# Hi/lo value operands paired into one wide matmul for the attention-value and GLA products, with a new tile pool tag, resized buffers and a smaller DMA scratch

A Trainium2 kernel in Tile, reviewed for correctness before it was run.

## The reference

~~~python
import math
import jax, jax.numpy as jnp
from jax import lax
import numpy as np
D_MODEL = 1024
BATCH = 1
SEQ = 256
DEPTH = 2
CHUNK = 64
Q_BLOCK = 128
EPS = 1e-6
GLA_HEADS = 4
GLA_DK = 64
GLA_DV = 128
GLA_RANK = 16
GLA_TAU = 16.0
DSA_HEADS = 4
DSA_HD = 128
IDX_HEADS = 8
IDX_HD = 64
TOPK_MAX = 256
DIFF_HEADS = 4
DIFF_HD = 64
BR_W = 512
N_BRANCH = 3
SIZES = [
    GLA_HEADS * GLA_DK, GLA_HEADS * GLA_DK, GLA_HEADS * GLA_DV, GLA_RANK, BR_W,
    DSA_HEADS * DSA_HD, DSA_HEADS * DSA_HD, DSA_HEADS * DSA_HD,
    IDX_HEADS * IDX_HD, IDX_HD, IDX_HEADS, BR_W,
    DIFF_HEADS * 2 * DIFF_HD, DIFF_HEADS * 2 * DIFF_HD, DIFF_HEADS * 2 * DIFF_HD, BR_W,
    N_BRANCH * D_MODEL,
]
N_IN = int(sum(SIZES))
SPLIT_AT = [int(s) for s in np.cumsum(SIZES)[:-1]]
kernel_name = "hybrid_gla_dsa_diff_chunk_causal"
F32 = jnp.float32
def _rms(x, g=None):
    xf = x.astype(F32)
    y = xf * lax.rsqrt(jnp.mean(xf * xf, axis=-1, keepdims=True) + EPS)
    if g is not None:
        y = y * g.astype(F32)
    return y.astype(x.dtype)
def _chunk_visible(start, n_q, n_k):
    pos_q = start + jnp.arange(n_q)
    vis_end = (pos_q // CHUNK + 1) * CHUNK
    return jnp.arange(n_k)[None, :] < vis_end[:, None]
def _to_blocks(a, nb):
    return a.reshape((a.shape[0], nb, Q_BLOCK) + a.shape[2:]).swapaxes(0, 1)
def _gla(q, k, v, a_lr, wa2, ba, norm_g):
    B, T, _ = q.shape
    nc = T // CHUNK
    shp = (B, nc, CHUNK, GLA_HEADS)
    q = q.astype(F32).reshape(shp + (GLA_DK,)) * GLA_DK ** -0.5
    k = k.astype(F32).reshape(shp + (GLA_DK,))
    v = v.astype(F32).reshape(shp + (GLA_DV,))
    log_a = jax.nn.log_sigmoid((a_lr @ wa2 + ba).astype(F32)) / GLA_TAU
    log_a = log_a.reshape(shp + (GLA_DK,))
    cum = jnp.cumsum(log_a, axis=2)
    total = cum[:, :, -1]
    k_dec = k * jnp.exp(total[:, :, None] - cum)
    u = jnp.einsum('bnchk,bnchv->nbhkv', k_dec, v)
    decay = jnp.exp(total).transpose(1, 0, 2, 3)
    def step(S, inp):
        a, uc = inp
        S = a[..., None] * S + uc
        return S, S
    S0 = jnp.zeros((B, GLA_HEADS, GLA_DK, GLA_DV), F32)
    _, states = lax.scan(step, S0, (decay, u))
    o = jnp.einsum('bnchk,nbhkv->bnchv', q, states)
    o = _rms(o, norm_g)
    return o.reshape(B, T, GLA_HEADS * GLA_DV)
def _dsa(q, k, v, iq, ik, iw, qn_g, kn_g):
    B, T, _ = q.shape
    nb = T // Q_BLOCK
    topk = min(TOPK_MAX, T // 4)
    q = _rms(q.reshape(B, T, DSA_HEADS, DSA_HD), qn_g)
    k = _rms(k.reshape(B, T, DSA_HEADS, DSA_HD), kn_g)
    v = v.reshape(B, T, DSA_HEADS, DSA_HD)
    iq = iq.reshape(B, T, IDX_HEADS, IDX_HD)
    iw = iw.astype(F32) * IDX_HEADS ** -0.5
    starts = jnp.arange(nb) * Q_BLOCK
    def one(inp):
        qb, iqb, iwb, start = inp
        allowed = _chunk_visible(start, Q_BLOCK, T)
        dots = jnp.einsum('bqhd,bsd->bqhs', iqb, ik, preferred_element_type=F32) * IDX_HD ** -0.5
        score = jnp.einsum('bqhs,bqh->bqs', jax.nn.relu(dots), iwb)
        score = jnp.where(allowed[None], score, -jnp.inf)
        top_val, top_idx = lax.top_k(score, topk)
        valid = jnp.isfinite(top_val)
        k_sel = jax.vmap(lambda kk, ii: kk[ii])(k, top_idx)
        v_sel = jax.vmap(lambda vv, ii: vv[ii])(v, top_idx)
        logits = jnp.einsum('bqhd,bqshd->bhqs', qb, k_sel, preferred_element_type=F32) * DSA_HD ** -0.5
        logits = jnp.where(valid[:, None], logits, -jnp.inf)
        p = jax.nn.softmax(logits, axis=-1).astype(v.dtype)
        return jnp.einsum('bhqs,bqshd->bqhd', p, v_sel)
    out = lax.map(one, (_to_blocks(q, nb), _to_blocks(iq, nb), _to_blocks(iw, nb), starts))
    return out.swapaxes(0, 1).reshape(B, T, DSA_HEADS * DSA_HD)
def _diff(q, k, v, qn_g, kn_g, lq1, lk1, lq2, lk2, lambda_init):
    B, T, _ = q.shape
    nb = T // Q_BLOCK
    q = _rms(q.reshape(B, T, DIFF_HEADS, 2, DIFF_HD), qn_g)
    k = _rms(k.reshape(B, T, DIFF_HEADS, 2, DIFF_HD), kn_g)
    v = v.reshape(B, T, DIFF_HEADS, 2 * DIFF_HD)
    lam = (jnp.exp(jnp.sum(lq1.astype(F32) * lk1.astype(F32)))
           - jnp.exp(jnp.sum(lq2.astype(F32) * lk2.astype(F32))) + lambda_init)
    starts = jnp.arange(nb) * Q_BLOCK
    def one(inp):
        qb, start = inp
        allowed = _chunk_visible(start, Q_BLOCK, T)
        logits = jnp.einsum('bqhcd,bshcd->bhcqs', qb, k, preferred_element_type=F32) * DIFF_HD ** -0.5
        logits = jnp.where(allowed, logits, -jnp.inf)
        p = jax.nn.softmax(logits, axis=-1)
        attn = (p[:, :, 0] - lam * p[:, :, 1]).astype(v.dtype)
        return jnp.einsum('bhqs,bshd->bqhd', attn, v)
    out = lax.map(one, (_to_blocks(q, nb), starts)).swapaxes(0, 1)
    out = _rms(out) * (1.0 - lambda_init)
    return out.reshape(B, T, DIFF_HEADS * 2 * DIFF_HD)
def setup_inputs(seed: int = 0) -> dict:
    key = jax.random.key(seed)
    ks = jax.random.split(key, 16)
    nrm = jax.random.normal
    L = DEPTH
    return {
        "x": nrm(ks[0], (BATCH, SEQ, D_MODEL), F32),
        "norm_g": 1.0 + 0.02 * nrm(ks[1], (L, D_MODEL), F32),
        "w_in": nrm(ks[2], (L, D_MODEL, N_IN), F32) * D_MODEL ** -0.5,
        "gla_wa2": nrm(ks[3], (L, GLA_RANK, GLA_HEADS * GLA_DK), F32) * GLA_RANK ** -0.5,
        "gla_ba": 1.0 + 0.1 * nrm(ks[4], (L, GLA_HEADS * GLA_DK), F32),
        "gla_norm_g": 1.0 + 0.02 * nrm(ks[5], (L, GLA_DV), F32),
        "dsa_qn_g": 1.0 + 0.02 * nrm(ks[6], (L, DSA_HD), F32),
        "dsa_kn_g": 1.0 + 0.02 * nrm(ks[7], (L, DSA_HD), F32),
        "diff_qn_g": 1.0 + 0.02 * nrm(ks[8], (L, DIFF_HD), F32),
        "diff_kn_g": 1.0 + 0.02 * nrm(ks[9], (L, DIFF_HD), F32),
        "diff_lq1": 0.1 * nrm(ks[10], (L, DIFF_HD), F32),
        "diff_lk1": 0.1 * nrm(ks[11], (L, DIFF_HD), F32),
        "diff_lq2": 0.1 * nrm(ks[12], (L, DIFF_HD), F32),
        "diff_lk2": 0.1 * nrm(ks[13], (L, DIFF_HD), F32),
        "w_br": nrm(ks[14], (L, N_BRANCH, BR_W, D_MODEL), F32) * BR_W ** -0.5,
        "w_out": nrm(ks[15], (L, D_MODEL, D_MODEL), F32) * D_MODEL ** -0.5,
    }
def reference(x, norm_g, w_in, gla_wa2, gla_ba, gla_norm_g, dsa_qn_g, dsa_kn_g, diff_qn_g, diff_kn_g,
              diff_lq1, diff_lk1, diff_lq2, diff_lk2, w_br, w_out):
    B, T, _ = x.shape
    for l in range(DEPTH):
        h = _rms(x, norm_g[l])
        proj = h @ w_in[l]
        (gq, gk, gv, ga, gz, bq, bk, bv, iq, ik, iw, bz,
         cq, ck, cv, cz, gate) = jnp.split(proj, SPLIT_AT, axis=-1)
        lambda_init = 0.8 - 0.6 * math.exp(-0.3 * l)
        y_a = _gla(gq, gk, gv, ga, gla_wa2[l], gla_ba[l], gla_norm_g[l]).astype(x.dtype) * jax.nn.silu(gz)
        y_b = _dsa(bq, bk, bv, iq, ik, iw, dsa_qn_g[l], dsa_kn_g[l]) * jax.nn.silu(bz)
        y_c = _diff(cq, ck, cv, diff_qn_g[l], diff_kn_g[l], diff_lq1[l], diff_lk1[l],
                    diff_lq2[l], diff_lk2[l], lambda_init) * jax.nn.silu(cz)
        g = jax.nn.sigmoid(gate.reshape(B, T, N_BRANCH, D_MODEL))
        merged = (g[:, :, 0] * (y_a @ w_br[l, 0])
                  + g[:, :, 1] * (y_b @ w_br[l, 1])
                  + g[:, :, 2] * (y_c @ w_br[l, 2]))
        x = x + merged @ w_out[l]
    return x
_drawn_inputs = setup_inputs
def setup_inputs(seed=0):
    import zlib
    import numpy as np
    out = dict(_drawn_inputs(seed))
    spreads = {}
    factors = {'gla_norm_g': 5.429,
     'dsa_qn_g': 8.0,
     'dsa_kn_g': 8.0,
     'diff_qn_g': 6.161,
     'diff_kn_g': 6.248,
     'diff_lq1': 3.288,
     'diff_lk1': 4.727,
     'diff_lq2': 8.0,
     'diff_lk2': 8.0}
    for name, (base, spread) in spreads.items():
        noise = np.random.default_rng([zlib.crc32(name.encode()), seed]).standard_normal(out[name].shape)
        drawn = base * np.exp(spread * noise) if base else spread * noise
        out[name] = __import__('jax').numpy.asarray(drawn.astype(out[name].dtype))
    for name, factor in factors.items():
        out[name] = (out[name] * factor).astype(out[name].dtype)
    return out
~~~

## The kernel before

This version passed the check below.

~~~python
import math
from contextlib import ExitStack
import concourse.bass as bass
import concourse.tile as tile
from concourse import mybir
from concourse._compat import with_exitstack
F32 = mybir.dt.float32
F32R = mybir.dt.float32r
BF16 = mybir.dt.bfloat16
AF = mybir.ActivationFunctionType
OP = mybir.AluOpType
AX = mybir.AxisListType.X
PSUM = bass.MemoryType.PSUM
L, T, D, BR = 2, 256, 1024, 512
NB = 3
P = 128
NOSYNC = mybir.DependencyInfo(mybir.DependencyClass.NoSync, mybir.DependencyReason.DATA)
CH = 512
KD8 = D // P
EPS = 1e-6
SMALL = 104
TOPK = 64
HALVES = ((slice(0, 64), slice(64, 128)), (slice(64, 128), slice(0, 64)))
NEG = -1e30
MASKED = -3.0e38
TAKEN = -3.4028234e38
COL = dict(gq=0, gk=256, gv=512, ga=1024, gz=1040, bq=1552, bk=2064, bv=2576, iq=3088, ik=3600,
           iw=3664, bz=3672, cq=4184, ck=4696, cv=5208, cz=5720, gate=6232)
ORDER = ["bq", "cq", "ck", "gate2", "cz", "bk", "cv", "gq", "iq", "bv", "gv", "gz", "bz", "gate0", "gate3",
         "gate4", "br0", "gate5", "gate1", "br1", "out00", "out10", "out01", "out11"]
BRANCHES = (0, 2, 1)
UNIT, NUNIT = {}, 0
for _c in ORDER:
    UNIT[_c] = NUNIT
    NUNIT += 2 * NB if _c.startswith("br") else 2 if _c.startswith("out") else 4
def columns(*widths):
    at, res = 0, {}
    for name, w in widths:
        res[name] = (at, at + w)
        at += w
    return res, at
PK, NPK = columns(("ind", 2), ("qg", L), ("kg", L), ("dqg", L), ("dkg", L), ("glag", L * P))
PT, NPT = columns(("m0", P), ("m1", P), ("lam", L * 4 * 64))
HOLD = 3
MERGE_WAIT = 4
WARM = 10
AHEAD1 = 2
FIRST = 1
Y = dict(sm0=0, qk0=1, qk=3, dsa0=6, dec0=8, diff0=1, gla0=0, att0=3, top=1, blog=2, bpT=11, by=6, clog=4,
         cpT=2, cy=2, za=17, q2=5, st=27, go=9)
BUFS = dict(w2=6, kp=25, w4=6, ev=2, raw=5, wt=6, ahead=21)
@with_exitstack
def trunk(ctx: ExitStack, tc: tile.TileContext, x_in, units, wsmall, eye, pack, ptmp, wa2b, out):
    nc = tc.nc
    V, A, G, TE = nc.vector, nc.scalar, nc.gpsimd, nc.tensor
    cp = ctx.enter_context(tc.tile_pool(name="cp", bufs=1))
    wp = ctx.enter_context(tc.tile_pool(name="wp", bufs=1))
    sp = ctx.enter_context(tc.tile_pool(name="sp", bufs=1))
    pp = ctx.enter_context(tc.tile_pool(name="pp", bufs=4, space=PSUM))
    cnt = [0]
    def nm(s):
        cnt[0] += 1
        return f"{s}_{cnt[0]}"
    def w2(shape, dt=F32, n="w2"):
        return sp.tile(shape, dt, tag="w2", bufs=BUFS["w2"], name=nm(n))
    def ev(shape, dt=F32, n="ev"):
        return sp.tile(shape, dt, tag="ev", bufs=BUFS["ev"], name=nm(n))
    def kp(shape, dt=F32, n="kp"):
        return sp.tile(shape, dt, tag="kp", bufs=BUFS["kp"], name=nm(n))
    def w4(shape, dt=F32, n="w4"):
        return sp.tile(shape, dt, tag="w4", bufs=BUFS["w4"], name=nm(n))
    def tiny(w, n="t"):
        return sp.tile([P, w], F32, tag="tiny", bufs=24, name=nm(n))
    def pj(shape, n="pj"):
        return pp.tile(shape, F32, tag="pj", bufs=4, name=nm(n))
    def at(shape, n="at"):
        return pp.tile(shape, F32, tag="at", bufs=4, name=nm(n))
    half = cp.tile([P, 16], F32, name="half")
    warm = cp.tile([P, 16], F32, name="warm")
    hTh = cp.tile([P, KD8, T], F32R, name="hTh")
    hTl = cp.tile([P, KD8, T], F32R, name="hTl")
    x = cp.tile([P, 2, D], F32, name="x")
    HV = [slice(h * 512, h * 512 + 512) for h in range(2)]
    def xload(t):
        for h in HV:
            nc.sync.dma_start(x[:, t, h], x_in[t * P:(t + 1) * P, h])
    eyeg = cp.tile([P, P + L * KD8], F32, name="eyeg")
    ident, gT = eyeg[:, :P], eyeg[:, P:]
    pk = cp.tile([P, NPK], F32, name="pk")
    wah = cp.tile([P, L, 256], F32R, name="wah")
    wal = cp.tile([P, L, 256], F32R, name="wal")
    def pkc(name, a=0, b=None):
        s, e = PK[name]
        return pk[:, s + a:(e if b is None else s + b)]
    def ptc(pt, name, a=0, b=None):
        s, e = PT[name]
        return pt[:, s + a:(e if b is None else s + b)]
    class Stream:
        def __init__(self):
            self.made, self.splits, self.after = [], [], {}
        def hold(self, j, evac):
            if j < len(self.splits):
                for a, b in zip(self.splits[j], evac):
                    tc.add_manual_dep(a.ins, b.ins.name, NOSYNC, reason="order")
            else:
                self.after[j] = evac
        def need(self, i, ahead=None):
            ahead = BUFS["ahead"] if ahead is None else ahead
            while len(self.made) < min(L * NUNIT, i + 1 + ahead):
                j = len(self.made)
                raw = wp.tile([P, 1024], F32, tag="raw", bufs=BUFS["raw"], name=nm("raw"))
                nc.sync.dma_start(raw, units[j])
                hi = wp.tile([P, 1024], F32R, tag="whi", bufs=BUFS["wt"], name=nm("whi"))
                lo = wp.tile([P, 1024], F32R, tag="wlo", bufs=BUFS["wt"], name=nm("wlo"))
                self.splits.append((A.activation(hi, raw, AF.Copy), V.tensor_sub(lo, raw, hi.bitcast(F32))))
                if j in self.after:
                    self.hold(j, self.after[j])
                self.made.append((hi.rearrange("p (k n) -> p k n", k=2), lo.rearrange("p (k n) -> p k n", k=2)))
            return self.made[i]
    ws = Stream()
    class Flow:
        def __init__(self):
            self.tasks, self.done = [], set()
        def start(self, gen, wait, need=()):
            self.tasks.append([wait, set(need), gen])
        def pump(self):
            for task in list(self.tasks):
                if not task[1] <= self.done:
                    continue
                if task[0] > 0:
                    task[0] -= 1
                    continue
                try:
                    task[0] = next(task[2]) - 1
                except StopIteration:
                    self.tasks.remove(task)
        def until(self, marks):
            while not marks <= self.done:
                self.pump()
    flow = Flow()
    def mm3(ps, lh, ll, rh, rl, first, last):
        TE.matmul(ps, lh, rh, start=first, stop=False)
        TE.matmul(ps, lh, rl, start=False, stop=False)
        TE.matmul(ps, ll, rh, start=False, stop=last)
    def rstd(ss, n, dim):
        v, r = tiny(n, "v"), tiny(n, "r")
        G.tensor_scalar(v, ss, 1.0 / dim, EPS, op0=OP.mult, op1=OP.add)
        G.tensor_tensor(r, v, half[:, :n], op=OP.pow)
        return r
    def split(ps, shape, n, mk=None):
        mk = mk or w2
        hi, lo = mk(shape, F32R, n + "h"), mk(shape, F32R, n + "l")
        A.activation(hi, ps, AF.Copy)
        V.tensor_sub(lo, ps, hi.bitcast(F32))
        return hi, lo
    ss = [cp.tile([P, 2], F32, name=f"ss{t}") for t in range(2)]
    def sumsq(t, hf):
        junk = w2([P, 512], BF16, "junk")
        A.activation(junk, x[:, t, HV[hf]], AF.Square, scale=1.0 / math.sqrt(D), accum_out=ss[t][:, hf:hf + 1])
    def norm_in(l, t):
        v, r = tiny(1, "v"), tiny(1, "r")
        V.scalar_tensor_tensor(v, ss[t][:, 0:1], EPS, ss[t][:, 1:2], op0=OP.add, op1=OP.add)
        G.tensor_tensor(r, v, half[:, :1], op=OP.pow)
        tt = slice(t * P, t * P + P)
        for hf in range(2):
            h = w2([P, 512], F32, "h")
            V.tensor_scalar_mul(h, x[:, t, HV[hf]], r)
            ps = at([P, 4, P], "hps")
            for j in range(4):
                TE.transpose(ps[:, j], h[:, j * P:(j + 1) * P], ident)
            for j in range(4):
                k = 4 * hf + j
                g = gT[:, l * KD8 + k:l * KD8 + k + 1]
                e = (A.activation(hTh[:, k, tt], ps[:, j], AF.Copy, scale=g),
                     V.scalar_tensor_tensor(hTl[:, k, tt], ps[:, j], g, hTh[:, k, tt].bitcast(F32),
                                            op0=OP.mult, op1=OP.subtract))
        if t == 0:
            ws.hold(l * NUNIT + HOLD, e)
    def project(jobs):
        for ps, lhs, u, r, nk, ts in jobs:
            for i in r:
                wh, wl = ws.need(u + i)
                for kk in range(2):
                    k = 2 * i + kk
                    for t in ts:
                        mm3(ps[t], *lhs(k, t), wh[:, kk], wl[:, kk], k == 0, k == nk - 1)
                    flow.pump()
    def hT(k, t):
        return hTh[:, k, t * P:(t + 1) * P], hTl[:, k, t * P:(t + 1) * P]
    def accs(c):
        return [pj([P, CH], c) for _ in range(2)]
    def proj(c, base, nu=4, lhs=hT, u=None):
        ps = accs(c)
        project([(ps, lhs, base + UNIT[c] if u is None else u, range(nu), 2 * nu, (0, 1))])
        return ps
    def proj_first(base):
        p0, p1 = accs(ORDER[0]), accs(ORDER[1])
        u0, u1 = base + UNIT[ORDER[0]], base + UNIT[ORDER[1]]
        project([(p0, hT, u0, range(4), KD8, (0,)), (p1, hT, u1, range(AHEAD1), KD8, (0,)),
                 (p0, hT, u0, range(4), KD8, (1,))])
        yield p0
        project([(p1, hT, u1, range(AHEAD1), KD8, (1,)), (p1, hT, u1, range(AHEAD1, 4), KD8, (0, 1))])
        yield p1
    def headnorm(ps, nh, dh):
        sq = ev([P, CH], F32, "sq")
        A.activation(sq, ps, AF.Square)
        ss = tiny(nh, "ss")
        V.tensor_reduce(ss, sq.rearrange("p (h d) -> p h d", h=nh), axis=AX, op=OP.add)
        r = rstd(ss, nh, dh)
        n = ev([P, CH], F32, "qn")
        V.tensor_tensor(n.rearrange("p (h d) -> p h d", h=nh), ps.rearrange("p (h d) -> p h d", h=nh),
                        r.unsqueeze(2).to_broadcast([P, nh, dh]), op=OP.mult)
        return n
    def transposed(n):
        ps = at([P, 4, P], "qkT")
        for b in range(4):
            TE.transpose(ps[:, b], n[:, b * P:(b + 1) * P], ident)
        return ps
    def qkT(n, gain, hi, lo):
        ps = transposed(n)
        A.activation(hi, ps, AF.Copy, scale=gain)
        V.scalar_tensor_tensor(lo, ps, gain, hi.bitcast(F32), op0=OP.mult, op1=OP.subtract)
    def silu2(ps, n):
        th = ev([P, CH], F32, "th")
        A.activation(th, ps, AF.Tanh, scale=0.5)
        o = kp([P, CH], F32, n)
        V.scalar_tensor_tensor(o, th, 1.0, ps, op0=OP.add, op1=OP.mult)
        return o
    def yT(y):
        ps = at([P, 4, P], "yT")
        for b in range(4):
            TE.transpose(ps[:, b], y[:, b * P:(b + 1) * P], ident)
        return [[a[:, k] for k in range(4)] for a in split(ps, [P, 4, P], "yT", kp)]
    m01 = cp.tile([P, 2, P], F32R, name="m01")
    negi = cp.tile([P, P], BF16, name="negi")
    rowsb = cp.tile([P, P], BF16, name="rowsb")
    colsb = cp.tile([P, T], BF16, name="colsb")
    gains = cp.tile([P, 2 * L], F32, name="gains")
    nlam = cp.tile([P, L], F32, name="nlam")
    def constants():
        nc.sync.dma_start(pk, pack)
        pt = w4([P, NPT], F32, "pt")
        nc.sync.dma_start(pt, ptmp)
        wa = w2([P, L, 256], F32, "wa")
        nc.sync.dma_start(wa, wa2b)
        A.activation(wah, wa, AF.Copy)
        V.tensor_sub(wal, wa, wah.bitcast(F32))
        A.activation(m01[:, 0], ptc(pt, "m0"), AF.Copy)
        A.activation(m01[:, 1], ptc(pt, "m1"), AF.Copy)
        A.activation(negi, ident, AF.Copy, scale=NEG)
        G.memset(rowsb[:, :64], 1.0)
        G.memset(rowsb[:, 64:], 0.0)
        G.memset(colsb[:, :T - 64], 0.0)
        G.memset(colsb[:, T - 64:], NEG)
        V.tensor_scalar_mul(gains[:, :L], pkc("qg"), 1.0 / math.sqrt(128.0))
        V.tensor_scalar_mul(gains[:, L:], pkc("dqg"), 0.125)
        for l in range(L):
            li = 0.8 - 0.6 * math.exp(-0.3 * l)
            e = tiny(2, "lame")
            for i in range(2):
                pr = sp.tile([P, 64], F32, tag="lamp", bufs=2, name=nm("lamp"))
                s = tiny(1, "lams")
                V.tensor_mul(pr, ptc(pt, "lam", (l * 4 + 2 * i) * 64, (l * 4 + 2 * i + 1) * 64),
                             ptc(pt, "lam", (l * 4 + 2 * i + 1) * 64, (l * 4 + 2 * i + 2) * 64))
                V.tensor_reduce(s, pr, axis=AX, op=OP.add)
                A.activation(e[:, i:i + 1], s, AF.Exp)
            d = tiny(1, "lamd")
            V.tensor_sub(d, e[:, 1:2], e[:, 0:1])
            V.tensor_scalar_add(nlam[:, l:l + 1], d, -li)
    idle = w2([P, CH], BF16, "idle")
    V.memset(idle, 0.0)
    ps = pj([P, CH], "idle")
    for _ in range(WARM):
        TE.matmul(ps, idle[:, :P], idle, start=True, stop=True)
    G.memset(half, -0.5)
    A.activation(warm, half, AF.Tanh)
    xload(0)
    nc.sync.dma_start(eyeg, eye)
    for t in range(2):
        for h in range(2):
            sumsq(t, h)
        norm_in(0, t)
        if t == 0:
            ws.need(FIRST, 0)
            xload(1)
    for l in range(L):
        base = l * NUNIT
        li = 0.8 - 0.6 * math.exp(-0.3 * l)
        yTs = {}
        wsh = wp.tile([P, KD8 * SMALL], F32R, tag="wsh", bufs=1, name=nm("wsh"))
        wsl = wp.tile([P, KD8 * SMALL], F32R, tag="wsl", bufs=1, name=nm("wsl"))
        wsh3 = wsh.rearrange("p (k n) -> p k n", k=KD8)
        wsl3 = wsl.rearrange("p (k n) -> p k n", k=KD8)
        bqT = [(kp([P, 4, P], F32R, "bqh"), kp([P, 4, P], F32R, "bql")) for _ in range(2)]
        bkT = (w4([P, 4, T], F32R, "bkh"), w4([P, 4, T], F32R, "bkl"))
        tts = [slice(t * P, t * P + P) for t in range(2)]
        def cq_task(mark, ps, dst):
            n = headnorm(ps, 8, 64)
            yield Y["qk"]
            ps, gain = transposed(n), gains[:, L + l:L + l + 1]
            for c, (own, other) in enumerate(HALVES):
                A.activation(dst[c][own], ps[own], AF.Copy, scale=gain[own])
            for c, (own, other) in enumerate(HALVES):
                V.scalar_tensor_tensor(dst[c][other], ps[own], gain[own], dst[c][own].bitcast(F32),
                                       op0=OP.mult, op1=OP.subtract)
            flow.done.add(mark)
        def ck_task(mark, ps, tt):
            n = headnorm(ps, 8, 64)
            yield Y["qk"]
            ps, gain = transposed(n), pkc("dkg", l, l + 1)
            for c, (own, other) in enumerate(HALVES):
                A.activation(ckT[c][own, :, tt], ps[own], AF.Copy, scale=gain[own])
                V.scalar_tensor_tensor(ckT[2 + c][own, :, tt], ps[own], gain[own], ckT[c][own, :, tt].bitcast(F32),
                                       op0=OP.mult, op1=OP.subtract)
                A.activation(ckT[c][other, :, tt], ps[own], AF.Copy, scale=gain[own])
            flow.done.add(mark)
        def qk_task(mark, ps, nh, dh, gain, hi, lo):
            n = headnorm(ps, nh, dh)
            yield Y["qk"]
            qkT(n, gain, hi, lo)
            flow.done.add(mark)
        smT = (sp.tile([P, T], F32R, tag="smh", bufs=1, name=nm("smh")),
               sp.tile([P, T], F32R, tag="sml", bufs=1, name=nm("sml")))
        ikT = (sp.tile([P, T], F32R, tag="ikh", bufs=1, name=nm("ikh")),
               sp.tile([P, T], F32R, tag="ikl", bufs=1, name=nm("ikl")))
        iws = sp.tile([P, 2, 8], F32, tag="iws", bufs=2, name=nm("iws"))
        def load_small():
            wsr = w4([P, KD8 * SMALL], F32, "wsr")
            nc.sync.dma_start(wsr, wsmall[l])
            A.activation(wsh, wsr, AF.Copy)
            V.tensor_sub(wsl, wsr, wsh.bitcast(F32))
        def small_task():
            G.memset(smT[0][96:P].bitcast(F32), 1.0)
            G.memset(smT[1][96:P].bitcast(F32), 0.0)
            ps = at([SMALL, T], "small")
            for k in range(KD8):
                mm3(ps, wsh3[:, k], wsl3[:, k], hTh[:, k], hTl[:, k], k == 0, k == KD8 - 1)
            sm = w2([P, T], F32, "sm")
            A.activation(sm[:SMALL], ps, AF.Copy)
            A.activation(ikT[0][0:64], ps[0:64], AF.Copy)
            A.activation(ikT[0][64:P], ps[0:64], AF.Copy)
            V.tensor_sub(ikT[1][0:64], ps[0:64], ikT[0][0:64].bitcast(F32))
            A.activation(ikT[1][64:P], ikT[1][0:64].bitcast(F32), AF.Copy)
            A.activation(smT[0][:SMALL], ps, AF.Copy)
            V.tensor_sub(smT[1][:SMALL], ps, smT[0][:SMALL].bitcast(F32))
            yield 3
            tp = at([P, 2, SMALL], "iw")
            for t in range(2):
                TE.transpose(tp[:, t], sm[:SMALL, tts[t]], ident[:SMALL, :SMALL])
            V.tensor_scalar_mul(iws, tp[:, :, 96:104], 0.125 / math.sqrt(8.0))
            flow.done.add("iw")
        def project_T(c):
            for bp in range(2):
                ps = pj([P, 2, T], c)
                for j in range(2):
                    cb = slice((2 * bp + j) * P, (2 * bp + j + 1) * P)
                    for k in range(KD8):
                        wh, wl = ws.need(base + UNIT[c] + k // 2)
                        mm3(ps[:, j], wh[:, k % 2, cb], wl[:, k % 2, cb], hTh[:, k], hTl[:, k], k == 0, k == KD8 - 1)
                        if k % 4 == 3:
                            flow.pump()
                yield ps
        def split_iq(ps):
            even, odd = w2([P, 2, T], F32R, "iqe"), w2([P, 2, T], F32R, "iqo")
            A.activation(even[0:64], ps[0:64], AF.Copy)
            A.activation(odd[64:P], ps[64:P], AF.Copy)
            V.tensor_sub(even[64:P], ps[0:64], even[0:64].bitcast(F32))
            V.tensor_sub(odd[0:64], ps[64:P], odd[64:P].bitcast(F32))
            return even, odd
        def dsa_index(t):
            S = (t + 1) * P
            acc = sp.tile([P, T], F32, tag="acc", bufs=2, name=nm("acc"))
            first = True
            per = CH // S
            for half_ in range(2):
                for b0 in range(0, 4, per):
                    ps = at([P, per, S], "dots")
                    for j in range(per):
                        b = b0 + j
                        q = iqT[b // 2][half_]
                        TE.matmul(ps[:, j], q[:, b % 2, tts[t]], ikT[0][:, :S], start=True, stop=False)
                        TE.matmul(ps[:, j], q[:, b % 2, tts[t]], ikT[1][:, :S], start=False, stop=True)
                    rl = w2([P, per, S], F32, "relu")
                    A.activation(rl, ps, AF.Relu)
                    for j in range(per):
                        h = 2 * (b0 + j) + half_
                        w = iws[:, t, h:h + 1]
                        if first:
                            V.tensor_scalar(acc[:, :S], rl[:, j], w, 0.0, op0=OP.mult, op1=OP.add)
                        else:
                            V.scalar_tensor_tensor(acc[:, :S], rl[:, j], w, acc[:, :S], op0=OP.mult, op1=OP.add)
                        first = False
                    yield 1
            G.memset(acc[0:64, S - 64:S], MASKED)
            work = sp.tile([P, T], F32, tag="work", bufs=2, name=nm("work"))
            src = acc
            for r in range(TOPK // 8):
                m8 = tiny(8, "m8")
                V.max(m8, src[:, :S])
                V.match_replace(work[:, :S], m8, src[:, :S], TAKEN)
                src = work
                yield Y["top"]
            ns = sp.tile([P, T], BF16, tag="ns", bufs=2, name=nm("ns"))
            nf = sp.tile([P, T], BF16, tag="nf", bufs=1, name=nm("nf"))
            V.tensor_tensor(ns[:, :S], work[:, :S], acc[:, :S], op=OP.is_equal)
            V.tensor_scalar(nf[:, :S], acc[:, :S], 0.0, 0.0, op0=OP.mult, op1=OP.not_equal)
            V.tensor_max(ns[:, :S], ns[:, :S], nf[:, :S])
            G.memset(ns[0:64, S - 64:S], 1.0)
            notsel[t] = ns
        def softmax_rows(ps, j, S, p, negm, sums, i):
            A.activation(p, ps[:, j], AF.Exp, bias=negm[:, i:i + 1], accum_out=sums[:, i:i + 1])
        def av(pT, vs, t):
            o = at([P, 4, P], "av")
            for h in range(4):
                hs = slice(h * P, h * P + P)
                for s in range(t + 1):
                    mm3(o[:, h], *pT[h][s], vs[s][0][:, hs], vs[s][1][:, hs], s == 0, s == t)
            return o
        def transposed_probs(pt, h0, per, t, pT):
            ps = at([P, per, t + 1, P], "pT")
            for j in range(per):
                for s in range(t + 1):
                    TE.transpose(ps[:, j, s], pt[:, j, s * P:(s + 1) * P], ident)
            hi, lo = split(ps, [P, per, t + 1, P], "pT")
            for j in range(per):
                pT[h0 + j] = [(hi[:, j, s], lo[:, j, s]) for s in range(t + 1)]
        def dsa_attend(t):
            S = (t + 1) * P
            per = CH // S
            sums, negm = tiny(4, "sums"), tiny(4, "negm")
            pT, prob = {}, {}
            for h0 in range(0, 4, per):
                ps = at([P, per, S], "blog")
                TE.matmul(ps, negi, notsel[t][:, :S].unsqueeze(1).to_broadcast([P, per, S]), start=True, stop=False)
                for j in range(per):
                    mm3(ps[:, j], bqT[t][0][:, h0 + j], bqT[t][1][:, h0 + j], bkT[0][:, h0 + j, :S],
                        bkT[1][:, h0 + j, :S], False, j == per - 1)
                V.tensor_reduce(negm[:, h0:h0 + per], ps, axis=AX, op=OP.max, negate=True)
                prob[h0] = w2([P, per, S], F32, "bp")
                for j in range(per):
                    softmax_rows(ps, j, S, prob[h0][:, j], negm, sums, h0 + j)
                yield 1
            rs = tiny(4, "rs")
            V.reciprocal(rs, sums)
            for h in range(4):
                p = prob[h // per * per][:, h % per]
                V.tensor_scalar_mul(p, p, rs[:, h:h + 1])
            yield Y["blog"]
            for h0 in range(0, 4, per):
                ps = at([P, per, t + 1, P], "pT")
                for j in range(per):
                    for s in range(t + 1):
                        TE.transpose(ps[:, j, s], prob[h0][:, j, s * P:(s + 1) * P], ident)
                hh = slice(h0, h0 + per)
                for s in range(t + 1):
                    hi, lo = (a[:, hh, tts[t]] if s == 0 else a[:, hh] for a in bpT[s])
                    A.activation(hi, ps[:, :, s], AF.Copy)
                    V.tensor_sub(lo, ps[:, :, s], hi.bitcast(F32))
                yield 1
            flow.done.add(f"bp{t}")
        def dsa_out():
            his, los = [], []
            for hp in range(2):
                o = at([P, 2, T], "av")
                for j in range(2):
                    h = 2 * hp + j
                    hs = slice(h * P, h * P + P)
                    v = [(a[:, hs] for a in val["bv"][s]) for s in range(2)]
                    mm3(o[:, j], *v[0], *(a[:, h] for a in bpT[0]), True, False)
                    mm3(o[:, j, P:], *v[1], *(a[:, h] for a in bpT[1]), False, True)
                y = w2([P, CH], F32, "yb")
                V.scalar_tensor_tensor(y, o.rearrange("p j t -> p (j t)"), 0.5, val["bz"][hp], op0=OP.mult, op1=OP.mult)
                hi, lo = split(y, [P, CH], "yb", kp)
                his.append(hi.rearrange("p (j t) -> p j t", j=2))
                los.append(lo.rearrange("p (j t) -> p j t", j=2))
                yield 1
            for t in range(2):
                yTs[1, t] = [[a[h // 2][:, h % 2, tts[t]] for h in range(4)] for a in (his, los)]
                flow.done.add(f"y1{t}")
        def dsa_task():
            flow.start(dsa_out(), Y["by"], {"bp0", "bp1", "bv", "bz"})
            yield from dsa_index(0)
            flow.start(dsa_attend(0), Y["att0"], {"bq0", "bk0"})
            yield from dsa_index(1)
            flow.start(dsa_attend(1), Y["att0"], {"bq1", "bk0", "bk1"})
        def diff_task(t):
            S = (t + 1) * P
            per = CH // S
            sums, negm = tiny(8, "sums"), tiny(8, "negm")
            ratio, c1 = tiny(4, "ratio"), tiny(4, "c1")
            pT, prob = {}, {}
            for h0 in range(0, 4, per):
                for c in range(2):
                    i0 = c * 4 + h0
                    ps = at([P, per, S], "clog")
                    TE.matmul(ps, rowsb, colsb[:, T - S:].unsqueeze(1).to_broadcast([P, per, S]),
                              start=True, stop=False)
                    for j in range(per):
                        h = h0 + j
                        q = cqT[t][c]
                        TE.matmul(ps[:, j], q[:, h], ckT[c][:, h, :S], start=False, stop=False)
                        TE.matmul(ps[:, j], q[:, h], ckT[2 + c][:, h, :S], start=False, stop=j == per - 1)
                    V.tensor_reduce(negm[:, i0:i0 + per], ps, axis=AX, op=OP.max, negate=True)
                    p = w2([P, per, S], F32, "cp")
                    for j in range(per):
                        softmax_rows(ps, j, S, p[:, j], negm, sums, i0 + j)
                    prob[h0, c] = p
                    yield 1
                hh = slice(h0, h0 + per)
                r2 = tiny(4, "r2")
                V.reciprocal(r2[:, :per], sums[:, 4 + h0:4 + h0 + per])
                V.scalar_tensor_tensor(ratio[:, hh], r2[:, :per], nlam[:, l:l + 1], sums[:, hh],
                                       op0=OP.mult, op1=OP.mult)
                V.reciprocal(c1[:, hh], sums[:, hh])
                for j in range(per):
                    V.scalar_tensor_tensor(prob[h0, 0][:, j], prob[h0, 1][:, j], ratio[:, h0 + j:h0 + j + 1],
                                           prob[h0, 0][:, j], op0=OP.mult, op1=OP.add)
            yield Y["clog"]
            for h0 in range(0, 4, per):
                transposed_probs(prob[h0, 0], h0, per, t, pT)
                yield 1
            yield Y["cpT"]
            o = av(pT, val["cv"], t)
            ss = tiny(4, "ss")
            junk = w2([P, CH], F32, "junk")
            for h in range(4):
                A.activation(junk[:, h * P:(h + 1) * P], o[:, h], AF.Square, scale=c1[:, h:h + 1],
                             accum_out=ss[:, h:h + 1])
            r = rstd(ss, 4, 128)
            f = tiny(4, "f")
            V.scalar_tensor_tensor(f, r, 0.5 * (1.0 - li), c1, op0=OP.mult, op1=OP.mult)
            y = w2([P, CH], F32, "yc")
            for h in range(4):
                hs = slice(h * P, h * P + P)
                V.scalar_tensor_tensor(y[:, hs], o[:, h], f[:, h:h + 1], val["cz"][t][:, hs], op0=OP.mult, op1=OP.mult)
            yield Y["cy"]
            yTs[2, t] = yT(y)
            flow.done.add(f"y2{t}")
        Es, kd, q2T = [], [], []
        decay = tiny(4, "decay")
        def decay_task():
            za = at([P, 2, 256], "za")
            for t in range(2):
                mm3(za[:, t], smT[0][:, tts[t]], smT[1][:, tts[t]], wah[:, l], wal[:, l], True, True)
            ab = w2([P, 2, 256], F32, "ab")
            A.activation(ab, za, AF.Abs)
            A.activation(ab, ab, AF.Exp, scale=-1.0)
            A.activation(ab, ab, AF.Ln, bias=1.0)
            la = w2([P, 2, 256], F32, "la")
            V.scalar_tensor_tensor(la, za, 0.0, ab, op0=OP.min, op1=OP.subtract)
            lah, lal = split(la, [P, 2, 256], "la")
            yield Y["za"]
            dec = at([P, 4], "dec")
            for h in range(4):
                for c in range(2):
                    TE.matmul(dec[c * 64:c * 64 + 64, h:h + 1], la[:, 1, h * 64:h * 64 + 64],
                              pkc("ind", c, c + 1), start=True, stop=True)
            A.activation(decay, dec, AF.Exp, scale=1.0 / 16.0)
            for t in range(2):
                Dp = at([P, 2, 256], "D")
                for c in range(2):
                    TE.matmul(Dp[:, c], m01[:, c], lah[:, t], start=True, stop=False)
                    TE.matmul(Dp[:, c], m01[:, c], lal[:, t], start=False, stop=True)
                E = kp([P, 2, 256], F32, "E")
                G.memset(E[64:P, 0], 0.0)
                A.activation(E[0:64, 0], Dp[0:64, 0], AF.Exp, scale=1.0 / 16.0)
                A.activation(E[:, 1], Dp[:, 1], AF.Exp, scale=1.0 / 16.0)
                Es.append(E)
                yield 1
            flow.done.add("dec")
        def gqk_task(ps_):
            q2s = []
            for t, ps in enumerate(ps_):
                q2 = w2([P, 4, 2, 64], F32, "q2")
                G.memset(q2[0:64, :, 1], 0.0)
                G.memset(q2[64:P, :, 0], 0.0)
                A.activation(q2[0:64, :, 0], ps[0:64, 0:256].rearrange("p (h d) -> p h d", h=4), AF.Copy)
                A.activation(q2[64:P, :, 1], ps[64:P, 0:256].rearrange("p (h d) -> p h d", h=4), AF.Copy)
                kf = w2([P, 4, 2, 64], F32, "kf")
                for c in range(2):
                    V.tensor_mul(kf[:, :, c], ps[:, 256:512].rearrange("p (h d) -> p h d", h=4),
                                 Es[t][:, c].rearrange("p (h d) -> p h d", h=4))
                kd.append(split(kf, [P, 4, 2, 64], "kd", kp))
                q2s.append(q2)
            yield Y["q2"]
            for t in range(2):
                qps = at([P, 4, P], "q2T")
                for h in range(4):
                    TE.transpose(qps[:, h], q2s[t][:, h].rearrange("p c d -> p (c d)"), ident)
                q2T.append(split(qps, [P, 4, P], "q2T", kp))
                yield 1
            flow.done.add("gq")
        def gla_task():
            carry = None
            S, o = [], []
            for t in range(2):
                sps = at([P, 4, P], "state")
                for h in range(4):
                    lh = kd[t][0][:, h].rearrange("p c d -> p (c d)")
                    ll = kd[t][1][:, h].rearrange("p c d -> p (c d)")
                    hs = slice(h * P, h * P + P)
                    mm3(sps[:, h], lh, ll, val["gv"][t][0][:, hs], val["gv"][t][1][:, hs], True, True)
                if t == 0:
                    carry = w2([P, 4, P], F32, "carry")
                    A.activation(carry[0:64], sps[64:P], AF.Copy)
                    A.activation(carry[64:P], sps[64:P], AF.Copy)
                    S.append(split(sps, [P, 4, P], "S"))
                else:
                    sd = w2([P, 4, P], F32, "sd")
                    V.tensor_tensor(sd, carry, decay.unsqueeze(2).to_broadcast([P, 4, P]), op=OP.mult)
                    V.tensor_tensor(sd, sps, sd, op=OP.add)
                    S.append(split(sd, [P, 4, P], "S"))
                yield 1
            ys = []
            for t in range(2):
                yield 1
                o = at([P, 4, P], "go")
                for h in range(4):
                    mm3(o[:, h], q2T[t][0][:, h], q2T[t][1][:, h], S[t][0][:, h], S[t][1][:, h], True, True)
                ss = tiny(4, "ss")
                junk = w2([P, CH], F32, "junk")
                for h in range(4):
                    A.activation(junk[:, h * P:(h + 1) * P], o[:, h], AF.Square, scale=0.125, accum_out=ss[:, h:h + 1])
                r = rstd(ss, 4, 128)
                f = tiny(4, "f")
                V.tensor_scalar_mul(f, r, 0.125 * 0.5)
                y = w2([P, CH], F32, "ya")
                for h in range(4):
                    hs = slice(h * P, h * P + P)
                    V.scalar_tensor_tensor(y[:, hs], o[:, h], f[:, h:h + 1], val["gz"][t][:, hs], op0=OP.mult, op1=OP.mult)
                ys.append(y)
            for t in range(2):
                yield Y["go"]
                yTs[0, t] = yT(ys[t])
                flow.done.add(f"y0{t}")
        notsel, val, th, mT = {}, {}, {}, {}
        bpT = [[w4([P, 4, T], F32R, "bpT") for _ in range(2)], [w2([P, 4, P], F32R, "bpT") for _ in range(2)]]
        flow.done.clear()
        cqT = [[kp([P, 4, P], F32R, "cq") for _ in range(2)] for _ in range(2)]
        ckT = [w4([P, 4, T], F32R, "ck") for _ in range(4)]
        for c, (own, other) in enumerate(HALVES):
            G.memset(ckT[2 + c][other].bitcast(F32), 0.0)
        heads = {
            "bq": (4, 128, gains[:, l:l + 1], bqT),
            "bk": (4, 128, pkc("kg", l, l + 1), [[a[:, :, tt] for a in bkT] for tt in tts]),
        }
        def merge_task(n, m):
            for t in range(2):
                ps = at([P, 4, P], "mT")
                for k in range(4):
                    TE.transpose(ps[:, k], m[t][:, k * P:(k + 1) * P], ident)
                hi, lo = kp([P, 4, P], F32R, "mTh"), kp([P, 4, P], F32R, "mTl")
                A.activation(hi, ps, AF.Copy, scale=0.5)
                V.scalar_tensor_tensor(lo, ps, 0.5, hi.bitcast(F32), op0=OP.mult, op1=OP.subtract)
                mT[n, t] = (hi, lo)
                yield 1
        def branches(n):
            m = [kp([P, CH], F32, "m") for _ in range(2)]
            for i, b in enumerate(BRANCHES):
                flow.until({f"y{b}{t}" for t in range(2)})
                pb = proj(f"br{n}", base, 2, lambda k, t: (yTs[b, t][0][k], yTs[b, t][1][k]),
                          base + UNIT[f"br{n}"] + 2 * i)
                for t in range(2):
                    g = th.pop((2 * b + n, t))
                    if i == 0:
                        V.scalar_tensor_tensor(m[t], g, 1.0, pb[t], op0=OP.add, op1=OP.mult)
                    else:
                        V.scalar_tensor_tensor(g, g, 1.0, pb[t], op0=OP.add, op1=OP.mult)
                        V.tensor_add(m[t], m[t], g)
            flow.start(merge_task(n, m), MERGE_WAIT)
        flow.start(dsa_task(), Y["dsa0"], {"iq", "iw"})
        flow.start(decay_task(), Y["dec0"], {"iw"})
        for t in range(2):
            flow.start(diff_task(t), Y["diff0"], {"cq0", "cq1", "ck0", "ck1", "cv", "cz"})
        flow.start(gla_task(), Y["gla0"], {"gq", "gv", "gz"})
        firsts = proj_first(base)
        for c in ORDER:
            if c.startswith("out"):
                break
            if c.startswith("br"):
                branches(int(c[2]))
                continue
            if c == "bz":
                val[c] = [silu2(ps.rearrange("p j t -> p (j t)"), c) for ps in project_T(c)]
                flow.done.add(c)
                continue
            if c == "iq":
                iqT = [split_iq(ps) for ps in project_T(c)]
                flow.done.add(c)
                continue
            ps_ = next(firsts) if c in ORDER[:2] else proj(c, base)
            if c == "bq":
                load_small()
                if l == 0:
                    constants()
                flow.start(small_task(), Y["sm0"])
            if c in heads:
                nh, dh, gain, dst = heads[c]
                for t in range(2):
                    flow.start(qk_task(f"{c}{t}", ps_[t], nh, dh, gain, *dst[t]), Y["qk0"])
            elif c == "cq":
                for t in range(2):
                    flow.start(cq_task(f"{c}{t}", ps_[t], cqT[t]), Y["qk0"])
            elif c == "ck":
                for t in range(2):
                    flow.start(ck_task(f"{c}{t}", ps_[t], tts[t]), Y["qk0"])
            elif c == "gq":
                flow.start(gqk_task(ps_), 0, {"dec"})
            elif c.startswith("gate"):
                for t in range(2):
                    th[int(c[4]), t] = kp([P, CH], F32, "gate")
                    A.activation(th[int(c[4]), t], ps_[t], AF.Tanh, scale=0.5)
            elif c[1] == "v":
                val[c] = [split(ps, [P, CH], c, kp) for ps in ps_]
                flow.done.add(c)
            else:
                val[c] = [silu2(ps, c) for ps in ps_]
                if c == "gz":
                    for g in val[c]:
                        g3 = g.rearrange("p (h d) -> p h d", h=4)
                        G.tensor_tensor(g3, g3, pkc("glag", l * P, l * P + P).unsqueeze(1).to_broadcast([P, 4, P]),
                                        op=OP.mult)
                flow.done.add(c)
        po = {(n, t): pj([P, CH], "out") for n in range(2) for t in range(2)}
        po_end = at([P, 256], "out") if l + 1 == L else None
        for h, n, t in ((0, 0, 0), (0, 0, 1), (0, 1, 0), (0, 1, 1), (1, 0, 0), (1, 1, 0), (1, 0, 1), (1, 1, 1)):
            cols = [(po[n, t], slice(0, CH))]
            if (l, n, t) == (L - 1, 1, 1):
                cols = [(po[n, t][:, :256], slice(0, 256)), (po_end, slice(256, CH))]
            for ps, c in cols:
                for k in range(4):
                    wh, wl = ws.need(base + UNIT[f"out{n}{h}"] + k // 2)
                    hi, lo = mT[h, t]
                    mm3(ps, hi[:, k], lo[:, k], wh[:, k % 2, c], wl[:, k % 2, c],
                        h == 0 and k == 0, h == 1 and k == 3)
                    if k % 2:
                        flow.pump()
                if h == 0:
                    continue
                xc = x[:, t, n * CH + c.start:n * CH + c.stop]
                V.tensor_add(xc, ps, xc)
                if l + 1 == L:
                    nc.sync.dma_start(out[t * P:(t + 1) * P, n * CH + c.start:n * CH + c.stop], xc)
                else:
                    sumsq(t, n)
                    if n == 1:
                        norm_in(l + 1, t)
def _lay_out(inputs):
    import numpy as np
    g = {k: np.asarray(v) for k, v in inputs.items()}
    w_in, w_br, w_out = g["w_in"], g["w_br"], g["w_out"]
    f = w_in.dtype
    def unit(w):
        n, m = w.shape
        return w.reshape(2, P, m).transpose(1, 0, 2).reshape(P, 2 * m)
    units = np.empty((L * NUNIT, P, 1024), f)
    small = np.empty((L, P, KD8 * SMALL), f)
    i = 0
    for l in range(L):
        for name in ORDER:
            n = int(name[-1]) if name[-1].isdigit() else 0
            if name.startswith("br"):
                parts = [w_br[l, b, h * 256:h * 256 + 256, n * CH:n * CH + CH] for b in BRANCHES for h in range(2)]
            elif name.startswith("out"):
                n, h0 = int(name[3]), 512 * int(name[4])
                parts = [w_out[l, h0 + h * 256:h0 + h * 256 + 256, n * CH:n * CH + CH] for h in range(2)]
            else:
                c = COL["gate"] + CH * n if name.startswith("gate") else COL[name]
                parts = [w_in[l, h * 256:h * 256 + 256, c:c + CH] for h in range(4)]
            for p in parts:
                units[i] = unit(p)
                i += 1
        s = np.concatenate([w_in[l, :, COL["ik"]:COL["ik"] + 64], w_in[l, :, COL["ga"]:COL["ga"] + 16],
                            np.zeros((D, 16), f), w_in[l, :, COL["iw"]:COL["iw"] + 8]], axis=1)
        small[l] = s.reshape(KD8, P, SMALL).transpose(1, 0, 2).reshape(P, KD8 * SMALL)
    pack, ptmp = np.zeros((P, NPK), f), np.zeros((P, NPT), f)
    def put(name, a):
        dst, (s, e) = (pack, PK[name]) if name in PK else (ptmp, PT[name])
        dst[:, s:e] = a
    r = np.arange(P)
    put("m0", ((r[None, :] < r[:, None]) & (r[:, None] < 64)).astype(f))
    put("m1", (r[None, :] < r[:, None]).astype(f))
    put("ind", np.stack([(r < 64), r >= 0], axis=1).astype(f))
    put("qg", g["dsa_qn_g"].T)
    put("kg", g["dsa_kn_g"].T)
    put("dqg", np.concatenate([g["diff_qn_g"].T] * 2, axis=0))
    put("dkg", np.concatenate([g["diff_kn_g"].T] * 2, axis=0))
    put("glag", np.broadcast_to(g["gla_norm_g"].reshape(1, L * P), (P, L * P)))
    lam = np.stack([g["diff_lq1"], g["diff_lk1"], g["diff_lq2"], g["diff_lk2"]], axis=1)
    put("lam", np.broadcast_to(lam.reshape(1, L * 4 * 64), (P, L * 4 * 64)))
    eye = np.concatenate([np.eye(P, dtype=f), g["norm_g"].reshape(L * KD8, P).T], axis=1)
    wa2b = np.zeros((P, L, 256), f)
    wa2b[64:80] = g["gla_wa2"].transpose(1, 0, 2)
    wa2b[SMALL] = g["gla_ba"]
    return {"x": g["x"].reshape(T, D), "units": units, "wsmall": small, "eye": eye, "pack": pack, "ptmp": ptmp,
            "wa2b": np.ascontiguousarray(wa2b)}
def kernel(**inputs):
    import numpy as np
    import concourse.bacc as bacc
    from concourse.bass_utils import run_bass_kernel_spmd as run
    nc = bacc.Bacc("TRN2", target_bir_lowering=False, num_devices=1)
    arrays, args = {}, []
    for name, a in _lay_out(inputs).items():
        a = np.ascontiguousarray(a)
        arrays[f"in_{name}"] = a
        args.append(nc.dram_tensor(f"in_{name}", a.shape, mybir.dt.from_np(a.dtype), kind="ExternalInput").ap())
    out = nc.dram_tensor("out", (T, D), F32, kind="ExternalOutput").ap()
    with tile.TileContext(nc, schedule_with_timeline_sim=True) as tc:
        trunk(tc, *args, out)
    r = run(nc, [arrays], core_ids=[0])
    return r.results[0]["out"].reshape(1, T, D)
~~~

## The change

The three-matmul split product is replaced, in `av` and in the GLA state and output products, by `mm2`. One matmul streams the hi and lo value halves side by side, a second adds the lo-weight term, and `both` folds the two halves together on the way out of PSUM. The values (`cv`, `gv`) and the GLA states move to a 4 KiB `pair` tag so that hi and lo lie in one tile. The `kp` tag shrinks because `cv` and `gv` no longer live there, and the unused software-DMA scratch is cut to make room.

~~~diff
--- before.py
+++ after.py
@@ -47,9 +47,9 @@
 AHEAD1 = 2
 FIRST = 1
 Y = dict(sm0=0, qk0=1, qk=3, dsa0=6, dec0=8, diff0=1, gla0=0, att0=3, top=1, blog=2, bpT=11, by=6, clog=4,
          cpT=2, cy=2, za=17, q2=5, st=27, go=9)
-BUFS = dict(w2=6, kp=25, w4=6, ev=2, raw=5, wt=6, ahead=21)
+BUFS = dict(w2=6, kp=20, pair=6, w4=6, ev=2, raw=5, wt=6, ahead=21)
 @with_exitstack
 def trunk(ctx: ExitStack, tc: tile.TileContext, x_in, units, wsmall, eye, pack, ptmp, wa2b, out):
     nc = tc.nc
     V, A, G, TE = nc.vector, nc.scalar, nc.gpsimd, nc.tensor
@@ -141,8 +141,23 @@
     def mm3(ps, lh, ll, rh, rl, first, last):
         TE.matmul(ps, lh, rh, start=first, stop=False)
         TE.matmul(ps, lh, rl, start=False, stop=False)
         TE.matmul(ps, ll, rh, start=False, stop=last)
+    def mm2(ps, lh, ll, r, first, last):
+        TE.matmul(ps, lh, r, start=first, stop=last)
+        TE.matmul(ps[:, 0], ll, r[:, 0], start=False, stop=last)
+    def both(ps, o):
+        for i, p in enumerate(ps):
+            A.activation(o[:, 2 * i:2 * i + 2], p[:, :, 1], AF.Copy)
+            V.tensor_tensor(o[:, 2 * i:2 * i + 2], p[:, :, 0], o[:, 2 * i:2 * i + 2], op=OP.add)
+        return o
+    def pair(shape, n):
+        return sp.tile([P, 2] + shape, F32R, tag="pair", bufs=BUFS["pair"], name=nm(n))
+    def split2(ps, shape, n):
+        t = pair(shape, n)
+        A.activation(t[:, 0], ps, AF.Copy)
+        V.tensor_sub(t[:, 1], ps, t[:, 0].bitcast(F32))
+        return t
     def rstd(ss, n, dim):
         v, r = tiny(n, "v"), tiny(n, "r")
         G.tensor_scalar(v, ss, 1.0 / dim, EPS, op0=OP.mult, op1=OP.add)
         G.tensor_tensor(r, v, half[:, :n], op=OP.pow)
@@ -409,14 +424,13 @@
             notsel[t] = ns
         def softmax_rows(ps, j, S, p, negm, sums, i):
             A.activation(p, ps[:, j], AF.Exp, bias=negm[:, i:i + 1], accum_out=sums[:, i:i + 1])
         def av(pT, vs, t):
-            o = at([P, 4, P], "av")
+            ps = [at([P, 2, 2, P], "av") for _ in range(2)]
             for h in range(4):
-                hs = slice(h * P, h * P + P)
                 for s in range(t + 1):
-                    mm3(o[:, h], *pT[h][s], vs[s][0][:, hs], vs[s][1][:, hs], s == 0, s == t)
-            return o
+                    mm2(ps[h // 2][:, h % 2], *pT[h][s], vs[s][:, :, h * P:h * P + P], s == 0, s == t)
+            return both(ps, w2([P, 4, P], F32, "o"))
         def transposed_probs(pt, h0, per, t, pT):
             ps = at([P, per, t + 1, P], "pT")
             for j in range(per):
                 for s in range(t + 1):
@@ -593,31 +607,32 @@
         def gla_task():
             carry = None
             S, o = [], []
             for t in range(2):
-                sps = at([P, 4, P], "state")
+                ps = [at([P, 2, 2, P], "state") for _ in range(2)]
                 for h in range(4):
                     lh = kd[t][0][:, h].rearrange("p c d -> p (c d)")
                     ll = kd[t][1][:, h].rearrange("p c d -> p (c d)")
-                    hs = slice(h * P, h * P + P)
-                    mm3(sps[:, h], lh, ll, val["gv"][t][0][:, hs], val["gv"][t][1][:, hs], True, True)
+                    mm2(ps[h // 2][:, h % 2], lh, ll, val["gv"][t][:, :, h * P:h * P + P], True, True)
+                sps = both(ps, w2([P, 4, P], F32, "state"))
                 if t == 0:
                     carry = w2([P, 4, P], F32, "carry")
                     A.activation(carry[0:64], sps[64:P], AF.Copy)
                     A.activation(carry[64:P], sps[64:P], AF.Copy)
-                    S.append(split(sps, [P, 4, P], "S"))
+                    S.append(split2(sps, [4, P], "S"))
                 else:
                     sd = w2([P, 4, P], F32, "sd")
                     V.tensor_tensor(sd, carry, decay.unsqueeze(2).to_broadcast([P, 4, P]), op=OP.mult)
                     V.tensor_tensor(sd, sps, sd, op=OP.add)
-                    S.append(split(sd, [P, 4, P], "S"))
+                    S.append(split2(sd, [4, P], "S"))
                 yield 1
             ys = []
             for t in range(2):
                 yield 1
-                o = at([P, 4, P], "go")
+                ps = [at([P, 2, 2, P], "go") for _ in range(2)]
                 for h in range(4):
-                    mm3(o[:, h], q2T[t][0][:, h], q2T[t][1][:, h], S[t][0][:, h], S[t][1][:, h], True, True)
+                    mm2(ps[h // 2][:, h % 2], q2T[t][0][:, h], q2T[t][1][:, h], S[t][:, :, h], True, True)
+                o = both(ps, w2([P, 4, P], F32, "o"))
                 ss = tiny(4, "ss")
                 junk = w2([P, CH], F32, "junk")
                 for h in range(4):
                     A.activation(junk[:, h * P:(h + 1) * P], o[:, h], AF.Square, scale=0.125, accum_out=ss[:, h:h + 1])
@@ -710,9 +725,9 @@
                 for t in range(2):
                     th[int(c[4]), t] = kp([P, CH], F32, "gate")
                     A.activation(th[int(c[4]), t], ps_[t], AF.Tanh, scale=0.5)
             elif c[1] == "v":
-                val[c] = [split(ps, [P, CH], c, kp) for ps in ps_]
+                val[c] = [split(ps, [P, CH], c, kp) if c == "bv" else split2(ps, [CH], c) for ps in ps_]
                 flow.done.add(c)
             else:
                 val[c] = [silu2(ps, c) for ps in ps_]
                 if c == "gz":
@@ -797,9 +812,9 @@
 def kernel(**inputs):
     import numpy as np
     import concourse.bacc as bacc
     from concourse.bass_utils import run_bass_kernel_spmd as run
-    nc = bacc.Bacc("TRN2", target_bir_lowering=False, num_devices=1)
+    nc = bacc.Bacc("TRN2", target_bir_lowering=False, num_devices=1, dynamic_dma_scratch_size=256)
     arrays, args = {}, []
     for name, a in _lay_out(inputs).items():
         a = np.ascontiguousarray(a)
         arrays[f"in_{name}"] = a
~~~

## The check

The check is the build for the chip, then a run in the instruction-level simulator with its race detector on. The run must end, and the outputs must be finite and agree with the reference within bounds. The ways it can end:

A. it passes
B. a data race: two accesses to the same memory (SBUF, PSUM or DRAM) that nothing orders, a PSUM bank conflict among them
C. a semaphore race: a wait that different increments can meet, or an increment or clear that is not ordered with a wait and can change what the wait sees
D. deadlock or hang: instructions wait on each other for ever, whether the build finds the cycle, the simulator stops, or the run times out
E. NaN or inf turns up in an output or on the way
F. wrong values: finite, but they differ from the reference by more than the check allows
G. a read of memory that was never written or still holds another tile's data, or an access out of bounds
H. the build refuses the kernel: no space, an operand or instruction that the hardware rules do not allow, or a check of the builder such as low-precision accumulation
I. the chip stops the program with an error

## The review, before the run

**Shapes and operands.** `ps[h // 2][:, h % 2]` is [P,2,P], 256 fp32 inside one 2 KiB bank. `vs[s][:, :, h*P:h*P+P]` and `S[t][:, :, h]` are both [P,2,P]. `bv` keeps the old list form, which `dsa_out` still indexes. All `pair` halves are written as F32R. Safe.

**PSUM bits.** Each head's `start` matmul writes both halves, and `ll` then adds into `ps[:, 0]`, whose bits are set. Heads sharing a bank run one after the other, so a later `start` only clears the bits of a finished head. The extra `stop` before the `ll` matmul has no effect on hardware (the Trainium skill, "PSUM — Partial Sum Buffer"). A group check is a residual risk.

**`both`.** ScalarE copies the lo half to SBUF, then VectorE adds one PSUM input and one SBUF input. The lo·lo term is dropped as before. Numerics unchanged.

**Space.** By bytes per partition: about 32.6k in `cp`, 76.3k in `wp` and 103.3k in `sp` before. The change is −10,240 for `kp` and +24,576 for `pair`, giving about 226.6k. 224 KiB less 256 is 229,120, so it fits. All DMAs are issued from `nc.sync`, so the software-DMA scratch is unused.

**`pair`, `at`, `w2`.** `pair` holds cv 2, gv 2 and S 2 per layer, which is 6 of 6, and layer 1 reuses them after their last matmuls. `at` now needs two slots at once out of four. `w2` is oversubscribed in code order around `gqk_task`, but matmuls into `at` can run ahead and free `pT`. The GLA part needs fewer `w2` than before, since S left that tag.

**`kp`, 25 → 20.** This deserves the least trust. `cv` and `gv` are dead by the time of the branches, so moving them out does not lower the late peak. Counting pumps from the start of `cq` (8 per projection):

- `y2` is written at pumps 61 and 64.
- `dsa_index` starts at pump 71, and `dsa_attend(1)` marks `bp1` at 103.
- `dsa_out` writes its four `kp` tiles at 110 and 111.
- GLA writes `y0` at 102 and 111.
- `gate4` ends at pump 120, and then `branches(0)` begins.

The live `kp` tiles at that point are:

- twelve y tiles (branches 0 and 2 with two t, branch 1 with two head pairs, each hi and lo), all read again by `br1`;
- `gate2`, `gate0`, `gate3`, `gate4`, two tiles each, which makes eight.

That is exactly 20. The next `kp` first write is `V.scalar_tensor_tensor(m[t], g, 1.0, pb[t], op0=OP.add, op1=OP.mult)`. It needs a 21st slot while still reading `g`, its own gate tile.

Reordering could rescue this only by releasing one of the 20 first:

- `gate0` is released by the blocked instruction itself.
- `gate4` and `gate2` end at `V.tensor_add(m[t], m[t], g)`, which needs `m`. `gate3` ends in `br1`.
- The y tiles end at `br1`'s matmuls, which need `pj` slots. `br0`'s first `pb` pair holds two of the four, because its reader is the blocked write.
- The later `pb` pairs drain through the in-place `g` update. `gate5` then takes the other two `pj` slots, and its tanh needs `kp` tiles that come after `m` in code order.
- So `gate1` and `br1` never get accumulators.

Nothing can move. The old 25 slots covered this point (21) and the later `br1` peak of about 23.

Earlier pressure does resolve. When `bv` is evacuated, 22 tiles want 20 slots, but `dsa_attend(0)` can run ahead and free `bqT[0]`. `gz` then gets its slots when the state matmuls release `kd`.

**Races and semaphores.** Tile generates all waits, and no manual dependency was added.

A 0.07, B 0.01, C 0.01, D 0.82, E 0.01, F 0.02, G 0.01, H 0.04, I 0.01

Forecast: D

## The result

The version deadlocked.

~~~text
DeadlockException: Deadlock detected!
Tile m_603_2606 (needed by I-2646, InstTensorScalarPtr from kernel.py::681) is waiting for a slot of tag 'kp' of pool 'sp' (bufs=20); all of that tag's slots are held by gate_223_848, gate_224_850, gate_558_2399, gate_559_2401, gate_585_2524, gate_586_2526, gate_601_2602, gate_602_2604, yTh_370_1504, yTh_388_1607, yTh_552_2368, yTh_579_2495, yTl_371_1505, yTl_389_1608, yTl_553_2369, yTl_580_2496, ybh_573_2474, ybh_583_2514, ybl_574_2475, ybl_584_2515.
Tile gate1_651_2828 (needed by I-2836, InstMatmult from kernel.py::142) is waiting for a slot of tag 'pj' of pool 'pp' (bufs=4); all of that tag's slots are held by br0_605_2608, br0_606_2609, gate5_629_2732, gate5_630_2733.
Tile whi_576_2480 (needed by I-2482, InstActivation from kernel.py::115) is waiting for a slot of tag 'whi' of pool 'wp' (bufs=6); all of that tag's slots are held by whi_544_2314, whi_548_2338, whi_556_2383, whi_563_2407, whi_566_2425, whi_569_2443.
Tile raw_607_2610 (needed by I-2611, InstDMACopy from kernel.py::112) is waiting for a slot of tag 'raw' of pool 'wp' (bufs=5); all of that tag's slots are held by raw_575_2478, raw_589_2530, raw_592_2548, raw_595_2566, raw_598_2584.
If the tiles on a line above must be live at the same time, raise bufs= for their tag or give some of them another tag.
  line 823, in kernel: with tile.TileContext(nc, schedule_with_timeline_sim=True) as tc:
~~~

## The repair

A later version passed the same check. Against the failing version:

~~~diff
--- before.py
+++ after.py
@@ -48,7 +48,7 @@
 FIRST = 1
 Y = dict(sm0=0, qk0=1, qk=3, dsa0=6, dec0=8, diff0=1, gla0=0, att0=3, top=1, blog=2, bpT=11, by=6, clog=4,
          cpT=2, cy=2, za=17, q2=5, st=27, go=9)
-BUFS = dict(w2=6, kp=20, pair=6, w4=6, ev=2, raw=5, wt=6, ahead=21)
+BUFS = dict(w2=6, kp=21, pair=6, w4=6, ev=2, raw=4, wt=5, ahead=21)
 @with_exitstack
 def trunk(ctx: ExitStack, tc: tile.TileContext, x_in, units, wsmall, eye, pack, ptmp, wa2b, out):
     nc = tc.nc
@@ -143,8 +143,11 @@
         TE.matmul(ps, lh, rl, start=False, stop=False)
         TE.matmul(ps, ll, rh, start=False, stop=last)
     def mm2(ps, lh, ll, r, first, last):
-        TE.matmul(ps, lh, r, start=first, stop=last)
-        TE.matmul(ps[:, 0], ll, r[:, 0], start=False, stop=last)
+        if not last or first:
+            TE.matmul(ps, lh, r, start=first, stop=False)
+        TE.matmul(ps[:, 0], ll, r[:, 0], start=False, stop=first and last)
+        if last and not first:
+            TE.matmul(ps, lh, r, start=False, stop=True)
     def both(ps, o):
         for i, p in enumerate(ps):
             A.activation(o[:, 2 * i:2 * i + 2], p[:, :, 1], AF.Copy)
~~~

## Which parts matter

Each of these was run through the same check:

- only the part of the repair at lines 146 to 147 (from `TE.matmul(ps, lh, r, start=first, stop=last)`) of the failing version: deadlocked, as before

## Why

**The fault.** The line is `BUFS = dict(w2=6, kp=20, pair=6, w4=6, ev=2, raw=5, wt=6, ahead=21)`. The change moved `cv` and `gv` to the `pair` tag and cut `kp` from 25 to 20. However, `cv` and `gv` are finished with by the time `branches(0)` runs, so moving them does not lower the `kp` count there.

**The count at `branches(0)`.** These `kp` tiles come earlier in code order and are still needed:

- Eight `yT` tiles (branches 0 and 2, two values of `t`, hi and lo) and four `yb` tiles (branch 1, two head pairs, hi and lo): 12 y tiles. `br0` reads them, and `br1` reads all of them again.
- `gate2`, `gate0`, `gate3` and `gate4`, two tiles each: 8 tiles.

The total is 20. The message lists the same set as holders: eight `gate` tiles, eight `yTh`/`yTl` and four `ybh`/`ybl`.

**The waiter.** `m = [kp([P, CH], F32, "m") for _ in range(2)]` comes after all 20 in code order. The names `m_603`, then `br0_605` and `br0_606`, make `m_603` the tile `m[0]`. Its first write is `V.scalar_tensor_tensor(m[t], g, 1.0, pb[t], op0=OP.add, op1=OP.mult)`, which needs a 21st slot while it still reads a `gate0` tile.

**Why no holder lets go.**

- One `gate0` tile is last read by the blocked write, the other by the first write of `m[1]`, which comes after `m[0]` in the tag's order.
- `gate4` and `gate2` are last read by `V.tensor_add(m[t], m[t], g)`, which needs `m`.
- `gate3` and the y tiles are last read for `br1`, later in code order.

`br1` cannot start either. The blocked write is the reader of `br0_605`, and the first write of `m[1]`, which waits behind it, is the reader of `br0_606`, so these keep two of the four `pj` slots. `gate5_629` and `gate5_630` hold the other two. Their tanh writes `kp` tiles that come after `m` in code order, and tiles of one tag are first written in that order. `gate1_651` therefore waits for `pj`, as the second line of the message says. The `whi` and `raw` lines are consistent with the weight stream backing up behind the stopped matmuls.

**The repair.** `kp=21` gives `m[0]` its slot. The write then releases the `gate0` tile it read, and `m[1]` can take that slot. The adds into `m` follow and release `gate4` and `gate2`. This cures the deadlock and does not merely silence the check, because the missing slot exists.

A hand count in code order still reaches 22 at `gate1`: 12 y, `gate3` 2, `mT` 4, `gate5` 2, `gate1` 2. That does not block. The first `br1` matmuls can run ahead in the two `pj` slots that `gate5` gave up, and they release the four `y0` tiles. The same rescue is closed at `br0`, where every y tile has a second reader.

The `mm2` rewrite is not the cure, since that part alone deadlocked as before. Cutting `raw` to 4 and `wt` to 5 only removes slots, so neither can free a `kp` slot. They return 12,288 bytes per partition against 2,048 for the extra `kp` slot.

**Not settled.** `kp=21` alone was not run. Whether it fits without the `raw` and `wt` cuts is not shown. The failing version stopped at the deadlock, so no run shows whether its `mm2` order and `stop` flags would have passed later checks.

## On a chip

The fault does not reach a chip, because the scheduler raises `DeadlockException` while the kernel is being built and no program comes out. This rests on the tool message, which is raised at the `TileContext` line.

## The review in hindsight

The forecast, the letter and the cause were right. The deciding step was listing the `kp` tiles live when `branches(0)` begins, "That is exactly 20", and then following each holder's last reader to the blocked write of `m` or beyond it. The message shows the same 20 holders, and the same `pj` block with `br0` and `gate5` in the four slots.

One loose figure is the "later `br1` peak of about 23", given as something the old 25 slots covered. The repaired version passed with 21. A peak in code order is not a requirement where a later reader can run ahead: the first `br1` matmuls can release the `y0` tiles while `gate1` waits.

The remark on the extra `stop` in `mm2` was not tested by the failing run, which ended before showing it.

## What to carry to other kernels

When tiles are moved out of a shared tag and its `bufs` is cut, recount the tiles live at each first write in that tag, not at the highest count alone: here the count in code order is higher at `gate1` than at the write that blocked. The tiles that moved may already be dead at some of these points, and then the cut has nothing behind it there. Count the tile about to be written on top of its own inputs, since an input released only by that write cannot supply the slot. For each holder, find its last reader and ask whether that reader can run while the waiter is blocked, including whether it can still get PSUM slots.
